# A change to a kernel

A Trainium2 kernel in Tile. Each change is traced through the code before it is run; then its result is given, and at the end why.

## The inputs

From the reference program:

~~~python
D_MODEL = 1024
BATCH = 1
SEQ = 256
DEPTH = 2
GRID_W = 64
CTX_LEN = 256
Q_BLOCK = 128
ROPE_THETA = 10000.0
EPS = 1e-6
NA_HEADS = 4
NA_DH = 64
NA_KH = 8
NA_KW = 16
HY_W = 256
HY_SHORT = 3
HY_BANDS = 16
HY_EMB = 1 + 2 * HY_BANDS
HY_FFN = 64
HY_FAST_DECAY = 0.3
HY_SLOW_DECAY = 1.5
HY_TARGET = 1e-2
GQA_HEADS = 4
GQA_KV = 2
GQA_DH = 64
DIFF_HEADS = 4
DIFF_DH = 32
DIFF_DV = 64
N_BRANCH = 4
BRANCH_W = 256
PEER_HEADS = 8
PEER_NKEYS = 128
PEER_DK = 128
PEER_TOPK = 16
PEER_EXPERTS = PEER_NKEYS * PEER_NKEYS
PEER_CHUNK = 128
NA_W = NA_HEADS * NA_DH
GQA_QW = GQA_HEADS * GQA_DH
GQA_KVW = GQA_KV * GQA_DH
DIFF_QW = DIFF_HEADS * 2 * DIFF_DH
DIFF_VW = DIFF_HEADS * DIFF_DV
_SPLITS = (NA_W, NA_W, NA_W, 3 * HY_W, GQA_QW, GQA_KVW, GQA_KVW, DIFF_QW, DIFF_QW, DIFF_VW, N_BRANCH * D_MODEL)
SPLIT_IDX = tuple(int(s) for s in np.cumsum(_SPLITS)[:-1])
IN_W = int(sum(_SPLITS))
kernel_name = 'hybrid_diffusion_na_hyena_gqa_diff_peer'
~~~

The reference program's inputs, by name, type and shape:

~~~text
x: float32 [1, 256, 1024]
c: float32 [1, 1024]
ctx: float32 [1, 256, 1024]
c_ctx: float32 [1024]
w_mod: float32 [2, 1024, 6144]
b_mod: float32 [2, 6144]
norm1_g: float32 [2, 1024]
norm2_g: float32 [2, 1024]
w_in: float32 [2, 1024, 6912]
na_rpb: float32 [2, 4, 15, 31]
hy_short_w: float32 [2, 3, 768]
hy_short_b: float32 [2, 768]
hy_w1: float32 [2, 33, 64]
hy_b1: float32 [2, 64]
hy_w2: float32 [2, 64, 64]
hy_b2: float32 [2, 64]
hy_w3: float32 [2, 64, 64]
hy_b3: float32 [2, 64]
hy_w4: float32 [2, 64, 512]
hy_freq: float32 [2, 3, 64]
hy_bias: float32 [2, 256]
gqa_qn: float32 [2, 64]
gqa_kn: float32 [2, 64]
diff_lq1: float32 [2, 32]
diff_lk1: float32 [2, 32]
diff_lq2: float32 [2, 32]
diff_lk2: float32 [2, 32]
diff_subln: float32 [2, 64]
w_branch: float32 [2, 4, 256, 1024]
w_out: float32 [2, 1024, 1024]
peer_wq: float32 [2, 1024, 1024]
peer_keys: float32 [2, 8, 2, 128, 64]
peer_u: float32 [2, 16384, 1024]
peer_v: float32 [2, 16384, 1024]
final_g: float32 [1024]
~~~

## The kernel

This version passes the check below. Parts that the changes do not touch are left out, as marked.

~~~python
import math
from contextlib import ExitStack
import numpy as np
import concourse.bass as bass
import concourse.tile as tile
from concourse import mybir
F32 = mybir.dt.float32
F32R = mybir.dt.float32r
U32 = mybir.dt.uint32
I32 = mybir.dt.int32
AF = mybir.ActivationFunctionType
ALU = mybir.AluOpType
AX = mybir.AxisListType
PSUM = bass.MemoryType.PSUM
DRAM = bass.MemoryType.DRAM
P = 128
D = 1024
KD = 8
T = 512
EPS = 1e-6
DEPTH = 2
NU_MOD = 24
NEG = -1e30
TWO_PI = 2.0 * math.pi
C1 = 6.28125
C2 = float(np.float32(TWO_PI - 6.28125))
# ... lines 27 to 32 stand in the diff
CO_C64, CO_S64 = CO_MASK + 256, CO_MASK + 256 + 128
CO_C32, CO_S32 = CO_S64 + 128, CO_S64 + 128 + 64
N_CST = CO_S32 + 64
FO_WIN, FO_ZT, FO_DFT = 0, 1024, 1280
N_FC = FO_DFT + 512
SM_BMOD, SM_G1, SM_G2, SM_FG, SM_SHORT, SM_SUBLN = 0, 48, 56, 64, 72, 96
N_SM = 97
FS_FB, FS_W1, FS_W4 = 0, 6, 6 + 192
# ... lines 41 to 56 stand in the diff
        for i in range(32):
# ... lines 58 to 70 stand in the diff
    c = np.zeros((P, N_CST), f32)
    k = np.zeros((P, N_KEEP), f32)
    x = np.zeros((P, N_FC), f32)
    k[:, CO_ID:CO_ID + 128] = np.eye(P, dtype=f32)
# ... lines 75 to 84 left out
    fwd = np.concatenate([cos, s_nyq], axis=1)
# ... lines 86 to 92 left out
    inv = np.concatenate([ire, iim], axis=0)
# ... lines 94 to 98 left out
    wb = (ww * bands).astype(f32)
# ... lines 100 to 106 left out
    lo = np.clip(col - 8, 0, 48)
# ... lines 108 to 110 left out
    rows, cols = (np.arange(256) // 64).astype(f32), (np.arange(256) % 64).astype(f32)
    for half, oc, os in ((16, CO_C64, CO_S64), (8, CO_C32, CO_S32)):
# ... lines 113 to 119 left out
        c[:, oc:oc + 2 * w4] = np.concatenate(parts_c, 1).reshape(2, P, w4).transpose(1, 0, 2).reshape(P, 2 * w4)
        c[:, os:os + 2 * w4] = np.concatenate(parts_s, 1).reshape(2, P, w4).transpose(1, 0, 2).reshape(P, 2 * w4)
    return k, c, x
def lay_out(i):
    g = {k: np.asarray(v) for k, v in i.items()}
    a = {}
    h = np.concatenate([g['ctx'][0], g['x'][0]], axis=0)
    a['hT'] = h.T.reshape(KD, P, T).transpose(1, 0, 2)
    cc = np.stack([g['c_ctx'], g['c'][0]], axis=1)
    a['cT'] = cc.reshape(KD, P, 2).transpose(1, 0, 2)
    a['cR'] = cc.T
    a['kc'], a['cst'], a['fc'] = constants()
    def cols(w):
        m = w.shape[1] // 128
        return list(w.reshape(KD, P, m, 128).transpose(2, 1, 0, 3).reshape(m, P, 1024))
# ... lines 135 to 150 stand in the diff
            'gate': gates, 'out': cols(g['w_out'][l]), 'wq': cols(g['peer_wq'][l]),
        }
        for k, w in parts.items():
            for m, u in enumerate(w):
                U[l, k, m] = u
        sm = np.zeros((P, N_SM), np.float32)
        sm[:, SM_BMOD:SM_BMOD + 48] = g['b_mod'][l].reshape(48, P).T
        sm[:, SM_G1:SM_G1 + 8] = g['norm1_g'][l].reshape(8, P).T
        sm[:, SM_G2:SM_G2 + 8] = g['norm2_g'][l].reshape(8, P).T
        sm[:, SM_FG:SM_FG + 8] = g['final_g'].reshape(8, P).T
        sw = np.concatenate([g['hy_short_w'][l], g['hy_short_b'][l][None]], axis=0)
        sm[:, SM_SHORT:SM_SHORT + 24] = sw.reshape(4, 6, P).transpose(2, 1, 0).reshape(P, 24)
        sm[:, SM_SUBLN] = np.tile(g['diff_subln'][l], 2)
        SM.append(sm)
        fs = np.zeros((64, N_FS), np.float32)
        fs[:, FS_FB:FS_FB + 3] = g['hy_freq'][l].T
        fs[:, FS_FB + 3:FS_FB + 6] = np.stack([g['hy_b1'][l], g['hy_b2'][l], g['hy_b3'][l]], axis=1)
# ... lines 168 to 170 left out
        fs[:, FS_W4:FS_W4 + 512] = g['hy_w4'][l]
        FS.append(fs)
        RB.append(np.concatenate([g['gqa_qn'][l]] * 4 + [g['gqa_kn'][l]] * 2 + [g['diff_lq1'][l], g['diff_lk1'][l],
# ... lines 174 to 182 stand in the diff
    a['HB'] = np.stack(HB)
    a['keys'] = g['peer_keys'].transpose(0, 2, 4, 1, 3).reshape(DEPTH, P, 1024)
    pad = np.zeros((DEPTH, 4, 15, 127), np.float32)
    pad[..., 48:79] = g['na_rpb'][..., ::-1]
    a['rpb'] = pad
    a['U'] = g['peer_u'].reshape(DEPTH, P, P, KD, P).transpose(0, 2, 4, 3, 1).reshape(DEPTH, P, P, D)
    a['UR'] = g['peer_u'][0]
    a['V'] = g['peer_v'].reshape(DEPTH, P, P, D).transpose(0, 2, 1, 3)
    return {k: np.ascontiguousarray(v) for k, v in a.items()}
def run_all(gen):
    for _ in gen:
        pass
class Filler:
    def __init__(self):
        self.q = []
    def add(self, *gens):
        self.q += gens
    def step(self):
        while self.q:
            try:
                next(self.q[0])
                return True
            except StopIteration:
                self.q.pop(0)
        return False
    def flush(self):
        while self.step():
            pass
    def weave(self, main, per_step):
        due = 0.0
        for _ in main:
            due += per_step
# ... lines 215 to 222 stand in the diff
    keep = ctx.enter_context(tc.tile_pool(name="keep", bufs=1))
    wp = ctx.enter_context(tc.tile_pool(name="wp", bufs=2))
    sml = ctx.enter_context(tc.tile_pool(name="sml", bufs=2))
    psp = ctx.enter_context(tc.tile_pool(name="psp", bufs=1, space=PSUM))
    dr = ctx.enter_context(tc.tile_pool(name="dr", bufs=1, space=DRAM))
    def tap(name, t, c0=0):
        if dbg is not None and name in dbg:
            sp.dma_start(dbg[name][..., c0:], t[..., c0:])
    def mm_tile():
        return psp.tile([P, 512], F32, name="mm", bufs=3)
    def at_tile():
        return psp.tile([P, 512], F32, name="at", bufs=3)
    tick = [0]
    def po_tile():
        tick[0] ^= 1
        return psp.tile([P, 512], F32, name=f"po{tick[0]}")
    order = unit_order()
# ... lines 240 to 258 stand in the diff
            return r
        def split(self, upto):
            while self.split_to < min(upto, len(order)):
# ... lines 262 to 276 stand in the diff
            self.split(self.n + (1 if end else 2))
            if not end:
                self.load(self.n + 3)
            r = self.hl.pop(self.n)
            self.n += 1
            return r
    c0x = ctx.enter_context(ExitStack())
    c0 = c0x.enter_context(tc.tile_pool(name="c0", bufs=1))
    stx = ctx.enter_context(ExitStack())
    start = stx.enter_context(tc.tile_pool(name="start", bufs=1))
    un = Units()
# ... lines 288 to 297 stand in the diff
    s_acc = hT
    ones = keep.tile([P, P], F32, name="ones")
    dve.memset(ones, 1.0)
    epst = keep.tile([P, 1], F32, name="epst")
    dve.memset(epst, EPS)
    act.activation(cT, cT, AF.Silu)
    mods = [keep.tile([P, 48, 2], F32, name=f"mod{l}") for l in range(DEPTH)]
    coefs = [keep.tile([P, 4, KD, 2], F32, name=f"coef{l}") for l in range(DEPTH)]
    SMs = [keep.tile([P, N_SM], F32, name=f"small{l}") for l in range(DEPTH)]
    nh = keep.tile([P, KD, T], F32R, name="nh")
    nl = keep.tile([P, KD, T], F32R, name="nl")
    def transpose(o, i):
        pe.transpose(o, i, ident)
    def mm3(ps, w, x, first, last):
        pe.matmul(ps, w[0], x[0], start=first, stop=False)
        pe.matmul(ps, w[0], x[1], start=False, stop=False)
        pe.matmul(ps, w[1], x[0], start=False, stop=last)
    def rstd_of(dst, raw, inv, m):
        act.activation(dst, raw, AF.Abs_reciprocal_sqrt, bias=epst, scale=inv)
        dve.tensor_scalar(m, raw, inv, EPS, op0=ALU.mult, op1=ALU.add)
# ... lines 318 to 331 stand in the diff
        def sum(self, k):
            pe.matmul(self.ps[:, :self.n], ones, self.sq.pop(k)[:, :self.n], start=(k == 0), stop=(k == KD - 1))
        def result(self):
            n = self.n
            r = self.sqp.tile([P, T], F32, name="n_r", bufs=1)
            rstd_of(r[:, :n], self.ps[:, :n], 1.0 / D, self.sqp.tile([P, T], F32, name="n_t", bufs=1)[:, :n])
            return r
    def norm_apply(r, coef, ia, ib, t0, sqp, tok=None):
        for k in range(KD):
            x = sqp.tile([P, T], F32, name="n_x", bufs=3)
            dve.tensor_tensor(x[:, t0:], hT[:, k, t0:], r[:, :T - t0], op=ALU.mult)
            for s in range(2):
                if 256 * s >= t0:
                    sl = slice(256 * s, 256 * s + 256)
                    act.activation(x[:, sl], x[:, sl], AF.Identity, bias=coef[:, ib, k, s:s + 1],
                                   scale=coef[:, ia, k, s:s + 1])
            if tok is not None:
                if k % 4 == 0:
                    pt = at_tile()
                transpose(pt[:, (k % 4) * 128:(k % 4) * 128 + 128], x[:, :128])
                if k % 4 == 3:
                    act.activation(tok[:, (k - 3) * 128:(k + 1) * 128], pt, AF.Copy)
            act.activation(nh[:, k, t0:], x[:, t0:], AF.Copy)
            dve.tensor_tensor(nl[:, k, t0:], x[:, t0:], nh[:, k, t0:].bitcast(F32), op=ALU.subtract)
    def sine(dst, x, k):
        dve.tensor_scalar(k, x, 1.0 / TWO_PI, MAGIC, op0=ALU.mult, op1=ALU.add)
        dve.tensor_scalar(k, k, MAGIC, None, op0=ALU.subtract)
# ... lines 359 to 361 left out
        act.activation(dst, x, AF.Sin)
    def coef_of(l, u):
        mod, S = mods[l], SMs[l]
        for (o, g, sc, sh) in ((0, SM_G1, 1, 0), (2, SM_G2, 4, 3)):
            if u == 8 * sc + 8:
# ... lines 367 to 398 stand in the diff
    for l in range(DEPTH):
# ... lines 400 to 414 stand in the diff
        q0 = 256 if last else 0
        n = T - q0
        lam_init = 0.8 - 0.6 * math.exp(-0.3 * l)
        S, mod, coef = SMs[l], mods[l], coefs[l]
        with ExitStack() as ex:
            ew = ex.enter_context(tc.tile_pool(name=f"nw{l}", bufs=1))
            if l:
# ... lines 422 to 432 stand in the diff
            un.split(un.n + 1)
            norm_apply(r, coef, 0, 1, 0, ew)
            tap(f"n{l}h", nh.bitcast(F32))
            tap(f"n{l}l", nl.bitcast(F32))
        if l == 0:
            stx.close()
# ... lines 439 to 444 stand in the diff
            cst = mix.tile([P, N_CST], F32, name="cst")
            pool.dma_start(cst, I['cst'])
            spec = mix.tile([P, 5, 256], F32, name="spec")
            def spectra():
                FS, WIN, ZT, hb, fd = k4()[:64, :N_FS], k4(), k1()[:64], k1()[:1], k2()
                pool.dma_start(FS, I['FS'][l])
                pool.dma_start(ZT, I['fc'][:64, FO_ZT:FO_ZT + 256])
                pool.dma_start(WIN, I['fc'][:, FO_WIN:FO_WIN + 1024])
                pool.dma_start(hb, I['HB'][l])
                pool.dma_start(fd, I['fc'][:, FO_DFT:FO_DFT + 512])
                yield
                hs, hx, sk = k1()[:64], k1()[:64], k1()[:64]
# ... lines 457 to 506 left out
            def qk():
                return mix.tile([P, 2, T], F32, name="qk", bufs=4)
            def vt():
                return mix.tile([P, 4, 256], F32, name="v", bufs=3)
            def k4():
                return wk.tile([P, 1024], F32, name="k4", bufs=4)
            def k2():
                return wk.tile([P, 512], F32, name="k2", bufs=6)
            def k1():
                return wk.tile([P, 256], F32, name="k1", bufs=K1)
            LATE, K1 = (2, 8) if l else (2, 5)
            def y_pair():
                return wk.tile([P, 2, T], F32R, name="yh"), wk.tile([P, 2, T], F32R, name="yl")
# ... lines 520 to 523 left out
            def proj_n(ws, tt, ps):
                sl = slice(tt * 128, tt * 128 + 128)
# ... lines 526 to 532 left out
            def proj_na(t):
                for key, t0 in (("q", q0), ("k", 0)):
                    dst = t[key] = qk()
# ... lines 536 to 569 left out
            def proj_gqa(t):
                t["q"], t["k"], t["v"] = qk(), qk(), vt()
                late = []
                for part, nhd in ((0, 4), (1, 2)):
                    dst = t["q"] if part == 0 else t["k"]
                    w = pair('gqa')
                    goff = 0 if part == 0 else 256
                    for tt in range(q0 // 128 if part == 0 else 0, 4):
                        ps = mm_tile()
                        proj_n(w, tt, ps[:, :256])
                        x, sq = k1(), k1()
                        wd = nhd * 64
                        act.activation(x, ps[:, :256], AF.Copy)
                        if part == 1:
                            act.activation(t["v"][:, tt, :128], x[:, 128:], AF.Copy)
                        dve.tensor_tensor(sq[:, :wd], x[:, :wd], x[:, :wd], op=ALU.mult)
# ... lines 586 to 592 stand in the diff
                        if tt >= 2:
                            rope(sq[:, :wd].rearrange("p (h d) -> p h d", d=64), x3, CO_C64, CO_S64, tt - 2, nhd, 16)
                            x = sq
                        if len(late) == LATE:
                            turned(*late.pop(0))
                        late.append((dst, x, tt, nhd // 2))
                        if tt % 2:
                            yield
                for z in late:
                    turned(*z)
                yield
            def proj_diff(t):
# ... lines 605 to 607 left out
                late = []
# ... lines 609 to 652 left out
            def hyena(t, y):
# ... lines 654 to 678 left out
                yh, yl = y["y"] = y_pair()
                for s in range(s0, 2):
                    for c in range(2):
# ... lines 682 to 686 left out
                        sl = slice(s * 256, s * 256 + 256)
# ... lines 688 to 690 left out
            def soft_a(ps, nk, scale, bias=None):
                E = k2()
                st = wk.tile([P, 4], F32, name="at_s", bufs=8)
# ... lines 694 to 717 left out
            def attn(kind, t, y):
                tq, tk, tv = t["q"], t["k"], t["v"]
                yh, yl = y["y"] = y_pair()
                units = [(seg, c, hf, tt) for seg in range(q0 // 256, 2) for c in range(2) for hf in range(2) for tt in range(2)]
                st = {}
# ... lines 723 to 763 left out
                def s3(u):
# ... lines 765 to 774 left out
                    if hf == 1:
                        sl = slice(seg * 256, seg * 256 + 256)
# ... lines 777 to 779 left out
            def diff(t, y):
                dq, dk, dv = t["q"], t["k"], t["v"]
                yh, yl = y["y"] = y_pair()
                units = [(tt, h) for tt in range(q0 // 128, 4) for h in range(4)]
                st = {}
# ... lines 785 to 807 left out
                def s3(u):
                    tt, h = u
                    nk = 256 * (tt // 2 + 1)
                    if h == 0:
                        st["po", tt] = po_tile()
                    po, PT = st["po", tt], st.pop(("PT", u))
# ... lines 814 to 819 left out
                    sq = k1().rearrange("p (h d) -> p h d", d=64)
                    ms = wk.tile([P, 4], F32, name="g_ms")
                    r = wk.tile([P, 4], F32, name="g_r")
# ... lines 823 to 829 stand in the diff
                    tt, h = u
                    if h < 3:
                        return
                    o = st.pop(("o", tt))
                    ps = at_tile()
# ... lines 835 to 838 left out
                    split_to(yh[:, :, tt * 128:(tt + 1) * 128], yl[:, :, tt * 128:(tt + 1) * 128], o2)
                yield from pipeline((s1, s2, s3, s4), units)
            def merge(y, first):
                yh, yl = y["y"]
                for c in range(KD):
                    w = un.next('gate')
                    pg = mm_tile()
                    proj_t(w, pg, q0)
                    sg = k2()
# ... lines 848 to 864 stand in the diff
            def ytap(b, y):
                tap(f"y{l}_{b}h", y["y"][0].bitcast(F32), q0)
                tap(f"y{l}_{b}l", y["y"][1].bitcast(F32), q0)
            fill.add(proj_na(tn))
            fill.weave(spectra(), 0.7)
            fill.flush()
            lam()
            tap(f"naq{l}", tn["q"], q0)
            fill.add(proj_gqa(tg))
            fill.weave(attn("na", tn, ys[0]), 0.35)
            fill.flush()
            tap(f"gq{l}", tg["q"], q0)
            ytap(0, ys[0])
            fill.add(proj_diff(td), merge(ys[0], True))
# ... lines 879 to 897 left out
            up = px.enter_context(tc.tile_pool(name=f"up{l}", bufs=1))
            mtok = None if last else up.tile([P, D], F32, name="mtok")
            with ExitStack() as ex:
                ew = ex.enter_context(tc.tile_pool(name=f"ew2{l}", bufs=2))
                rm = Rms(q0, ew)
                for c in range(KD):
                    w = un.next('out')
                    ps = mm_tile()
                    proj_t(w, ps, q0)
                    if c > 0:
                        rm.sum(c - 1)
                    for s in range(q0 // 256, 2):
                        sl = slice(s * 256, s * 256 + 256)
                        dve.scalar_tensor_tensor(hT[:, c, sl], ps[:, sl], mod[:, 16 + c, s:s + 1], hT[:, c, sl],
                                                 op0=ALU.mult, op1=ALU.add)
# ... lines 913 to 919 stand in the diff
        d0 = q0 + NG * 128
        nd = T - d0
        ND = nd // 128
        NB = nd // 32
        ne, own = NE[l], NE_OWN[l]
        gd = dr.tile([4, NB, P, 32, 32], F32, name=f"gd{l}")
# ... lines 926 to 932 stand in the diff
            return eng.tensor_tensor(lo, r, h.bitcast(F32), op=ALU.subtract)
# ... lines 934 to 941 stand in the diff
            if j >= P:
                return
            w = us.pop(j)
            ps = po_tile()
            for k in range(KD):
                sl = slice(k * 128, k * 128 + 128)
                mm3(ps[:, :nd], (w[0][:, sl], w[1][:, sl]), (nh[:, k, d0:], nl[:, k, d0:]), k == 0, k == KD - 1)
            z = free.pop(0)
# ... lines 950 to 963 left out
        def early(upto):
            while nu[0] < upto:
                u_next()
                yield
        gabuf = up.tile([P, own, nd], F32, name="ga")
        free = list(range(ne))
# ... lines 970 to 980 stand in the diff
                    if e < P:
                        q.append(rows())
                        pool.indirect_dma_start(out=q[-1], out_offset=None, in_=tab,
                                                in_offset=bass.IndirectOffsetOnAxis(ap=gix[:, p, e:e + 1], axis=0))
                    if e < 2:
                        continue
                    e -= 2
                    g = q.pop(0)
                    if p == 0:
                        dve.scalar_tensor_tensor(g, g, 1.0, mtok, op0=ALU.mult, op1=ALU.mult, accum_out=dot[:, e:e + 1])
                    elif e == 0:
                        dve.tensor_scalar(acc, g, dot[:, e:e + 1], None, op0=ALU.mult)
                    else:
                        dve.scalar_tensor_tensor(acc, g, dot[:, e:e + 1], acc, op0=ALU.mult, op1=ALU.add)
                    yield
# ... lines 996 to 1001 stand in the diff
                    transpose(ps[:, k * 128:(k + 1) * 128], acc[:, (4 * h + k) * 128:(4 * h + k + 1) * 128])
                for k in range(4):
                    c = 4 * h + k
                    dve.scalar_tensor_tensor(hT[:, c, :128], ps[:, k * 128:(k + 1) * 128], mod[:, 40 + c, 0:1],
                                             hT[:, c, :128], op0=ALU.mult, op1=ALU.add)
                yield
# ... lines 1008 to 1013 stand in the diff
            iT = tk.tile([P, nd], F32, name="iT")
            jT = tk.tile([P, nd], F32, name="jT")
            gT = tk.tile([P, nd], F32, name="gT")
            KEYS = tk.tile([P, 1024], F32, name="keys")
            pool.dma_start(KEYS, I['keys'][l])
            rep = tk.tile([P, 256], F32, name="rep")
            bits = tk.tile([P, 16], U32, name="bits")
            dve.memset(bits, 15)
            def top16(v, ix, x):
                nn = x.shape[-1]
# ... lines 1024 to 1053 left out
            gp = tx.enter_context(tc.tile_pool(name=f"gp{l}", bufs=2))
# ... lines 1055 to 1057 left out
            def select(i):
# ... lines 1059 to 1075 left out
                sl = gp.tile([P, 2, 8, 16], U32, name="sl", bufs=1)
# ... lines 1077 to 1157 left out
            def both(a, b, na):
                live = True
                for _ in b:
                    for _ in range(na):
                        if live:
                            live = next(a, 0) is None
                    yield
                run_all(a)
# ... lines 1166 to 1168 left out
            def routing():
                first = range(NG, NG + 2)
                for u in range(0, 8, 2):
# ... lines 1172 to 1180 stand in the diff
                for i in range(NG + 1, NT):
                    more = lists((i + 1,), range(8)) if i + 1 < NT else iter(())
                    yield from both(scatter(i - 1, (0,2)), chain(select(i), more), 2)
                end = scatter(NT - 1, (0, 2, 4))
# ... lines 1185 to 1191 stand in the diff
                    yield from select(0)
            for _ in routing():
                fill.step()
            fill.flush()
        with ExitStack() as dx:
            dp = dx.enter_context(tc.tile_pool(name=f"dp{l}", bufs=3))
            accs = [[mm_tile(), at_tile()] for i in range(ND)]
            vs, Ws, G4, vr = {}, {}, {}, {}
            if last:
                fin = dx.enter_context(tc.tile_pool(name="fin", bufs=1))
            def load_v(j):
                if j < P:
                    vr[j] = dp.tile([P, D], F32, name="vr", bufs=2) if j else v0[0]
                    sp.dma_start(vr[j], I['V'][l, j])
# ... lines 1206 to 1210 left out
            def split_v(j):
                if j >= P:
                    return
                if j:
                    h, lo = dp.tile([P, D], F32R, name="vh"), dp.tile([P, D], F32R, name="vl")
                else:
                    h, lo = [x.bitcast(F32R) for x in v0[1:]]
                vs[j] = (h, lo)
                return halves(h, lo, vr.pop(j))
            def gate(j):
                if j >= P:
                    return
                z, ga = gas.pop(j)
                if z < own:
                    free.insert(0, z)
                elif j < 50:
                    free.append(z)
                g = G4[j // 4][:, :, j % 4, :]
                gv = ga.rearrange("p (b t) -> p b t", t=32)
                dve.tensor_tensor(gv, gv, g, op=ALU.mult)
                h = dp.tile([P, nd], F32R, name="Wh", bufs=4)
# ... lines 1232 to 1244 stand in the diff
            load_g(0)
            load_v(1)
            gate(0)
            for j in range(P):
                load_v(j + 2)
                load_g(j + 4)
# ... lines 1251 to 1265 stand in the diff
                    rws = fin.tile([P, 2, D], F32, name="rws")
                    wide = fin.tile([P, 2, P], F32, name="wide", bufs=1)
                    for q in range(2):
                        for hf in range(2):
                            for k in range(4):
                                c = 4 * hf + k
                                col = mod[:, 40 + c, 1:2] if q == 0 else S[:, SM_FG + c:SM_FG + c + 1]
                                dve.tensor_copy(wide[:, k % 2], col.to_broadcast([P, P]))
                                pe.matmul(scr[0][:, k * 128:(k + 1) * 128], wide[:, k % 2], ident, start=True, stop=True)
                                transpose(scr[1][:, k * 128:(k + 1) * 128], hT[:, c, 256 + q * 128:384 + q * 128])
# ... lines 1276 to 1282 stand in the diff
                for i in range(ND):
                    for h in range(2):
                        act.activation(at[i][:, h * 512:(h + 1) * 512], accs[i][h], AF.Copy)
                for c in range(KD):
                    ps = po_tile()
                    for i in range(ND):
                        transpose(ps[:, i * 128:(i + 1) * 128], at[i][:, c * 128:(c + 1) * 128])
                    for s, a, b in ((0, d0, 256), (1, 256, T)):
                        dve.scalar_tensor_tensor(hT[:, c, a:b], ps[:, a - d0:b - d0], mod[:, 40 + c, s:s + 1], hT[:, c, a:b],
                                                 op0=ALU.mult, op1=ALU.add)
            else:
                st = fin.tile([P, 2, 4], F32, name="fst")
                for i in range(2):
                    o = fin.tile([P, D], F32, name="o_out", bufs=2)
                    for h in range(2):
# ... lines 1298 to 1311 stand in the diff
    laid = lay_out(inputs)
    nc = _bacc.Bacc("TRN2", target_bir_lowering=False, num_devices=1)
    arrays, aps = {}, {}
    for name in _INS:
        arrays[f"in_{name}_dram"] = laid[name]
        aps[name] = nc.dram_tensor(f"in_{name}_dram", laid[name].shape, F32, kind="ExternalInput").ap()
    out = nc.dram_tensor("out_0_dram", (1, 256, D), F32, kind="ExternalOutput").ap()
# ... lines 1319 to 1323 left out
~~~

## The check

Each version is built for the chip and then run in the instruction-level simulator with its race detector on. The run must end, and the outputs must be finite and agree with the reference within bounds. A version can fail by a data race, a semaphore race, a deadlock, NaN or inf, wrong values, a read of memory that it has not written, or a refusal by the build. The simulator fills memory that was never written with NaN and refuses most reads of bytes that still belong to an earlier tile. Tile gives a tile its slot at its first write; tiles of one tag take their slots in the order in which the code first writes them, while other ready work may be reordered; a deadlock over slots is found when the kernel is built.

## Change 1, to the kernel above

~~~diff
--- before.py
+++ after.py
@@ -27,6 +27,7 @@
 C3 = float(np.float32(TWO_PI - 6.28125 - float(np.float32(TWO_PI - 6.28125))))
 MAGIC = 12582912.0
 PI_LO = 3.1415925
+RSQRT_BITS = 1597463007.0
 CO_ID, CO_IOTA, N_KEEP = 0, 128, 256
 CO_DFT, CO_IDFT = 0, 1024
 CO_MASK = CO_IDFT + 1024
@@ -41,16 +42,12 @@
 N_FS = FS_W4 + 512
 RB_QK, RB_LAM = 0, 384
 N_RB = 512
-N_MOD, N_MOD1 = 48, 16
-MOD1 = ((0, 8), (8, 32), (32, 40), (40, 48))
+N_MOD, N_MOD1, N_MOD2 = 48, 16, 48
 BRANCHES = (0, 2, 3, 1)
-UW = 1280
+LATE_MOD = [(1, 'modr', u) for u in range(N_MOD)] + [(0, 'modr', u) for u in range(N_MOD2, N_MOD)]
 def unit_order():
-    mod1 = lambda p: [(1, 'mod', u) for u in range(*MOD1[p])]
-    o = [(0, 'mod', u) for u in range(N_MOD1)]
+    o = []
     for l in range(DEPTH):
-        if l:
-            o += mod1(2)
         o += [(l, 'na', i) for i in range(6)]
         o += [(l, 'gqa', i) for i in range(4)]
         o += [(l, 'dif', i) for i in range(6)]
@@ -58,13 +55,12 @@
             if i == 8:
                 o += [(l, 'hyn', i) for i in range(6)]
             o += [(l, 'gate', i)]
-            if l == 0:
+            if l == 0 and N_MOD1 + i < N_MOD2:
                 o += [(0, 'modr', N_MOD1 + i)]
         o += [(l, 'out', i) for i in range(8)]
-        o += mod1(3 if l else 0)
         o += [(l, 'wq', i) for i in range(8)]
         if l == 0:
-            o += mod1(1)
+            o += LATE_MOD
     return o
 def constants():
     f32 = np.float32
@@ -135,16 +131,17 @@
     def rows(w):
         m = w.shape[1] // 256
         return list(w.reshape(2, 4, P, m, 256).transpose(3, 0, 2, 1, 4).reshape(2 * m, P, 1024))
-    U, SM, FS, RB, HB = {}, [], [], [], []
+    U, SM, FS, RB, HB, WB = {}, [], [], [], [], []
     for l in range(DEPTH):
         wi = g['w_in'][l]
         gq = [wi[:, 1536 + 64 * hh:1600 + 64 * hh] for hh in (0, 2, 1, 3)]
-        gates = []
+        gates, wbr = [], []
         for b in BRANCHES:
-            wb = g['w_branch'][l, b].reshape(2, P, 8, 128).transpose(2, 1, 0, 3).reshape(8, P, 256)
-            gates += [np.concatenate(z, axis=1) for z in zip(cols(wi[:, 2816 + D * b:2816 + D * (b + 1)]), wb)]
+            wbr.append(g['w_branch'][l, b].reshape(2, P, 8, 128).transpose(2, 1, 0, 3).reshape(8, P, 256))
+            gates += cols(wi[:, 2816 + D * b:2816 + D * (b + 1)])
+        WB.append(np.concatenate(wbr))
         parts = {
-            'mod': cols(g['w_mod'][l]), 'modr': list(g['w_mod'][l].T.reshape(48, P, D)), 'na': cols(wi[:, 0:512]) + rows(wi[:, 512:768]),
+            'modr': list(g['w_mod'][l].T.reshape(48, P, D)), 'na': cols(wi[:, 0:512]) + rows(wi[:, 512:768]),
             'gqa': rows(np.concatenate(gq + [wi[:, 1792:2048]], axis=1)),
             'dif': rows(np.concatenate([wi[:, 2560:2816], wi[:, 2048:2560]], axis=1)),
             'hyn': cols(np.concatenate([wi[:, 1024:1536], wi[:, 768:1024]], axis=1)),
@@ -174,9 +171,10 @@
                                  g['diff_lq2'][l], g['diff_lk2'][l]]))
         HB.append(g['hy_bias'][l][None])
     order = unit_order()
-    a['W'] = np.zeros((len(order), P, UW), np.float32)
-    for m, k in enumerate(order):
-        a['W'][m, :, :U[k].shape[1]] = U[k]
+    a['W'] = np.stack([U[k] for k in order])
+    a['WB'] = np.stack(WB)
+    m0 = cols(g['w_mod'][0])
+    a['W0'] = np.stack([m0[u] for k in range(0, KD, 2) for u in (k, k + 1, KD + k, KD + k + 1)])
     a['SM'] = np.stack(SM)
     a['FS'] = np.stack(FS)
     a['RB'] = np.stack(RB)
@@ -215,8 +213,9 @@
             while due >= 1.0:
                 self.step()
                 due -= 1.0
-NE_OWN = (5, 20)
-NE = (15, 36)
+NE_OWN = (10, 20)
+NE = (20, 36)
+TAIL = 3
 def body(ctx, tc, I, out, dbg=None):
     nc = tc.nc
     pe, act, dve, pool, sp = nc.tensor, nc.scalar, nc.vector, nc.gpsimd, nc.sync
@@ -240,19 +239,18 @@
     class Units:
         def __init__(self):
             self.n = self.loaded = self.split_to = 0
-            self.raw, self.hl = {}, {}
+            self.raw, self.hl, self.wb = {}, {}, {}
         def load(self, upto):
             while self.loaded < min(upto, len(order)):
                 m = self.loaded
-                w = UW if order[m][1] == 'gate' else 1024
-                if order[m][:2] == (0, 'mod'):
-                    self.raw[m] = start.tile([P, D], F32, name="mw", bufs=8)
-                else:
-                    self.raw[m] = wp.tile([P, UW], F32, name="wraw", bufs=3)[:, :w]
-                sp.dma_start(self.raw[m], I['W'][m][:, :w])
+                self.raw[m] = wp.tile([P, D], F32, name="wraw", bufs=3)
+                sp.dma_start(self.raw[m], I['W'][m])
+                if order[m][1] == 'gate':
+                    self.wb[m] = self.wbp.tile([P, 256], F32, name="wbraw", bufs=3)
+                    sp.dma_start(self.wb[m], I['WB'][order[m][0], order[m][2]])
                 self.loaded += 1
         def plain(self, kind):
-            assert order[self.n][1] == kind and kind[:3] == 'mod'
+            assert order[self.n][1] == kind == 'modr'
             self.load(self.n + 3)
             r = self.raw.pop(self.n)
             self.n += 1
@@ -262,15 +260,20 @@
                 m = self.split_to
                 self.load(m + 1)
                 self.split_to += 1
-                if order[m][1][:3] == 'mod':
+                if order[m][1] == 'modr':
                     continue
                 r = self.raw.pop(m)
-                w = r.shape[-1]
-                h = wp.tile([P, UW], F32R, name="wh", bufs=3)[:, :w]
-                lo = wp.tile([P, UW], F32R, name="wl", bufs=3)[:, :w]
+                h = wp.tile([P, D], F32R, name="wh", bufs=3)
+                lo = wp.tile([P, D], F32R, name="wl", bufs=3)
                 act.activation(h, r, AF.Copy)
                 (pool if order[m][1] == 'wq' else dve).tensor_tensor(lo, r, h.bitcast(F32), op=ALU.subtract)
                 self.hl[m] = (h, lo)
+                if order[m][1] == 'gate':
+                    r = self.wb.pop(m)
+                    h, lo = [self.wbp.tile([P, 256], F32R, name=f"wb{x}", bufs=3) for x in range(2)]
+                    act.activation(h, r, AF.Copy)
+                    dve.tensor_tensor(lo, r, h.bitcast(F32), op=ALU.subtract)
+                    self.hl[m] += (h, lo)
         def next(self, kind):
             assert order[self.n][1] == kind, (order[self.n], kind)
             end = kind == 'wq' and order[self.n][2] == 7
@@ -288,10 +291,14 @@
     fill = Filler()
     cT = keep.tile([P, KD, 2], F32, name="cT")
     sp.dma_start(cT, I['cT'])
-    un.load(1)
+    w0 = {}
+    def load_w0(g):
+        for m in range(4 * g, 4 * g + 4):
+            w0[m] = start.tile([P, D], F32, name="mw", bufs=8)
+            sp.dma_start(w0[m], I['W0'][m])
+    load_w0(0)
     kc = keep.tile([P, N_KEEP], F32, name="kc")
     pool.dma_start(kc, I['kc'])
-    un.load(2)
     ident = kc[:, CO_ID:CO_ID + 128]
     iota = kc[:, CO_IOTA:CO_IOTA + 128]
     hT = keep.tile([P, KD, T], F32, name="hT")
@@ -318,14 +325,25 @@
         dve.tensor_tensor(m, m, dst, op=ALU.mult)
         dve.scalar_tensor_tensor(m, m, -0.5, dst, op0=ALU.mult, op1=ALU.mult)
         dve.scalar_tensor_tensor(dst, m, 1.5, dst, op0=ALU.add, op1=ALU.mult)
+    def rstd_small(dst, raw, inv, m, t):
+        dve.tensor_scalar(m, raw, inv, EPS, op0=ALU.mult, op1=ALU.add)
+        dve.tensor_scalar(t.bitcast(U32), m.bitcast(U32), 1, None, op0=ALU.logical_shift_right)
+        dve.tensor_scalar(dst.bitcast(U32), t.bitcast(U32), -1.0, RSQRT_BITS, op0=ALU.mult, op1=ALU.add)
+        for _ in range(3):
+            dve.tensor_tensor(t, dst, dst, op=ALU.mult)
+            dve.scalar_tensor_tensor(t, t, -0.5, m, op0=ALU.mult, op1=ALU.mult)
+            dve.scalar_tensor_tensor(dst, t, 1.5, dst, op0=ALU.add, op1=ALU.mult)
     def split_to(h, lo, src):
         dve.tensor_copy(h, src)
         dve.tensor_tensor(lo, src, h.bitcast(F32), op=ALU.subtract)
+    def table_for_rstd():
+        act.activation(sml.tile([P, 1], F32, name="early"), epst, AF.Abs_reciprocal_sqrt)
     class Rms:
         def __init__(self, t0, sqp):
             self.t0, self.n, self.sqp, self.k = t0, T - t0, sqp, 0
             self.ps = po_tile()
             self.sq = {}
+            table_for_rstd()
         def square(self, k):
             self.sq[k] = self.sqp.tile([P, T], F32, name="n_sq", bufs=3)
             act.activation(self.sq[k][:, :self.n], hT[:, k, self.t0:], AF.Square)
@@ -367,32 +385,10 @@
                 dve.scalar_tensor_tensor(coefs[l][:, o], mod[:, sc * 8:sc * 8 + 8], 1.0,
                                          S[:, g:g + 8][:, :, None].to_broadcast([P, 8, 2]), op0=ALU.add, op1=ALU.mult)
                 dve.tensor_copy(coefs[l][:, o + 1], mod[:, sh * 8:sh * 8 + 8])
-    def adaln(l, u0, u1):
+    def adaln_row(l, u, w, crow, junk):
         mod, S = mods[l], SMs[l]
-        for u4 in range(u0, u1, 4):
-            ps = mm_tile()
-            m = min(4, u1 - u4)
-            for u in range(u4, u4 + m):
-                w = un.plain('mod')
-                for k in range(KD):
-                    pe.matmul(ps[:2, (u - u4) * 128:(u - u4) * 128 + 128], cT[:, k, :], w[:, k * 128:(k + 1) * 128],
-                              start=(k == 0), stop=(k == KD - 1))
-                if u % 2:
-                    yield
-            row = sml.tile([2, 512], F32, name="row", bufs=2)
-            act.activation(row[:, :m * 128], ps[:2, :m * 128], AF.Copy)
-            pt = mm_tile()
-            for j in range(m):
-                pe.transpose(pt[:, 2 * j:2 * j + 2], row[:, j * 128:(j + 1) * 128], ident[:2, :2])
-            dve.tensor_tensor(mod[:, u4:u4 + m], pt[:, :2 * m].rearrange("p (j s) -> p j s", s=2),
-                              S[:, SM_BMOD + u4:SM_BMOD + u4 + m][:, :, None].to_broadcast([P, m, 2]), op=ALU.add)
-            coef_of(l, u4 + m)
-        yield
-    def adaln_row(l, u, crow, junk):
-        mod, S = mods[l], SMs[l]
-        w = un.plain('modr')
         for s in range(2):
-            dve.scalar_tensor_tensor(w if s else junk, w, 1.0, crow[:, s], op0=ALU.mult, op1=ALU.mult,
+            dve.scalar_tensor_tensor(w if s else junk, w, 1.0, crow[s], op0=ALU.mult, op1=ALU.mult,
                                      accum_out=mod[:, u, s:s + 1])
         dve.tensor_scalar(mod[:, u], mod[:, u], S[:, SM_BMOD + u:SM_BMOD + u + 1], None, op0=ALU.add)
         coef_of(l, u + 1)
@@ -400,15 +396,41 @@
         pool.dma_start(SMs[l], I['SM'][l])
     for k in range(KD):
         sp.dma_start(hT[:, k], I['hT'][:, k])
-        if k % 2:
-            un.load(un.loaded + 1)
-    un.load(N_MOD1 + 2)
+    for g in range(1, 4):
+        load_w0(g)
+        un.load(g)
     crow = c0.tile([P, 2, D], F32, name="crow")
     junk = c0.tile([P, D], F32, name="junk")
     sp.dma_start(crow, bass.AP(tensor=I['cR'].tensor, offset=I['cR'].offset, ap=[[0, P], [D, 2], [1, D]]))
     for s in range(2):
         act.activation(crow[:, s], crow[:, s], AF.Silu)
-    fill.add(adaln(0, 0, N_MOD1))
+    crow_d = dr.tile([P, 2, D], F32, name="crow_d")
+    sp.dma_start(crow_d, crow)
+    def adaln_first():
+        halves = lambda x: x.rearrange("p (a k) s -> p a k s", a=2)
+        S, coef = SMs[0], coefs[0]
+        for g in range(4):
+            ps = mm_tile()
+            for m in range(4):
+                w = w0.pop(4 * g + m)
+                for k in range(KD):
+                    pe.matmul(ps[:2, m * 128:m * 128 + 128], cT[:, k, :], w[:, k * 128:(k + 1) * 128],
+                              start=(k == 0), stop=(k == KD - 1))
+            row = sml.tile([2, 512], F32, name="row", bufs=2)
+            act.activation(row, ps[:2], AF.Copy)
+            pt = at_tile()
+            for m in range(4):
+                pe.transpose(pt[:, 2 * m:2 * m + 2], row[:, m * 128:(m + 1) * 128], ident[:2, :2])
+            v = slice(2 * g, 2 * g + 2)
+            m2 = halves(mods[0][:, :N_MOD1])[:, :, v]
+            dve.tensor_tensor(m2, pt[:, :8].rearrange("p (a k s) -> p a k s", a=2, k=2),
+                              S[:, SM_BMOD:SM_BMOD + 16].rearrange("p (a k) -> p a k", a=2)[:, :, v][..., None].to_broadcast([P, 2, 2, 2]),
+                              op=ALU.add)
+            dve.scalar_tensor_tensor(coef[:, 0, v], m2[:, 1], 1.0, S[:, SM_G1 + 2 * g:SM_G1 + 2 * g + 2][:, :, None].to_broadcast([P, 2, 2]),
+                                     op0=ALU.add, op1=ALU.mult)
+            dve.tensor_copy(coef[:, 1, v], m2[:, 0])
+            yield
+    fill.add(adaln_first())
     h_src = I['hT']
     for l in range(DEPTH):
         last = l == DEPTH - 1
@@ -422,11 +444,9 @@
                 h_src = dr.tile([P, KD, T], F32, name="hspill")
                 sp.dma_start(h_src, hT)
             rm = Rms(0, ew)
-            if l:
-                fill.add(adaln(1, *MOD1[2]))
+            fill.step()
             for k in range(KD):
                 rm.square(k)
-                fill.step()
                 rm.sum(k)
             r = rm.result()
             fill.flush()
@@ -439,6 +459,7 @@
         with ExitStack() as mx:
             mix = mx.enter_context(tc.tile_pool(name=f"mix{l}", bufs=1))
             wk = mx.enter_context(tc.tile_pool(name=f"wk{l}", bufs=2))
+            un.wbp = mix
             R = mix.tile([P, N_RB], F32, name="rows")
             rb = I['RB'][l]
             pool.dma_start(R, bass.AP(tensor=rb.tensor, offset=rb.offset, ap=[[0, P], [1, N_RB]]))
@@ -586,7 +607,7 @@
                         ms = wk.tile([P, 4], F32, name="g_ms")
                         r = wk.tile([P, 4], F32, name="g_r")
                         dve.tensor_reduce(ms[:, :nhd], sq[:, :wd].rearrange("p (h d) -> p h d", d=64), axis=AX.X, op=ALU.add)
-                        rstd_of(r[:, :nhd], ms[:, :nhd], 1.0 / 64, wk.tile([P, 4], F32, name="g_t")[:, :nhd])
+                        rstd_small(r[:, :nhd], ms[:, :nhd], 1.0 / 64, *[wk.tile([P, 4], F32, name=f"g_t{z}")[:, :nhd] for z in range(2)])
                         x3 = x[:, :wd].rearrange("p (h d) -> p h d", d=64)
                         dve.tensor_tensor(x3, x3, r[:, :nhd][:, :, None].to_broadcast([P, nhd, 64]), op=ALU.mult)
                         dve.tensor_tensor(x[:, :wd], x[:, :wd], R[:, goff:goff + wd], op=ALU.mult)
@@ -823,7 +844,7 @@
                     act.activation(o, po[:, :256].rearrange("p (h d) -> p h d", d=64), AF.Copy)
                     dve.tensor_tensor(sq, o, o, op=ALU.mult)
                     dve.tensor_reduce(ms, sq, axis=AX.X, op=ALU.add)
-                    rstd_of(r, ms, 1.0 / 64, wk.tile([P, 4], F32, name="g_t"))
+                    rstd_small(r, ms, 1.0 / 64, *[wk.tile([P, 4], F32, name=f"g_t{z}") for z in range(2)])
                     dve.tensor_tensor(o, o, r[:, :, None].to_broadcast([P, 4, 64]), op=ALU.mult)
                     st["o", tt] = o
                 def s4(u):
@@ -848,17 +869,19 @@
                     act.activation(sg[:, q0:], pg[:, q0:], AF.Sigmoid)
                     pp = mm_tile()
                     for k in range(2):
-                        o = slice(1024 + k * 128, 1152 + k * 128)
-                        mm3(pp[:, q0:], (w[0][:, o], w[1][:, o]), (yh[:, k, q0:], yl[:, k, q0:]), k == 0, k == 1)
+                        o = slice(k * 128, k * 128 + 128)
+                        mm3(pp[:, q0:], (w[2][:, o], w[3][:, o]), (yh[:, k, q0:], yl[:, k, q0:]), k == 0, k == 1)
                     if first:
                         dve.tensor_tensor(s_acc[:, c, q0:], sg[:, q0:], pp[:, q0:], op=ALU.mult)
                     else:
                         dve.tensor_tensor(sg[:, q0:], sg[:, q0:], pp[:, q0:], op=ALU.mult)
                         dve.tensor_tensor(s_acc[:, c, q0:], s_acc[:, c, q0:], sg[:, q0:], op=ALU.add)
-                    if l == 0:
-                        adaln_row(0, mod_next[0], crow, junk)
+                    if order[un.n][1] == 'modr':
+                        adaln_row(0, mod_next[0], un.plain('modr'), (crow[:, 0], crow[:, 1]), junk)
                         mod_next[0] += 1
-                    yield
+                    if c % 2:
+                        yield
+                        yield
             mod_next = [N_MOD1]
             tn, tg, td, th = {}, {}, {}, {}
             ys = [{} for _ in range(4)]
@@ -913,7 +936,6 @@
                     rm.square(c)
                 rm.sum(KD - 1)
                 tap(f"hmid{l}", hT)
-                run_all(adaln(1, *MOD1[3 if last else 0]))
                 norm_apply(rm.result(), coef, 2, 3, q0, ew, mtok)
         NT = n // 128
         NG = 0 if last else 1
@@ -926,7 +948,7 @@
         us, ur, gas = {}, {}, {}
         def load_u(j):
             if j < P:
-                ur[j] = wp.tile([P, UW], F32, name="wraw", bufs=3)[:, :D]
+                ur[j] = wp.tile([P, D], F32, name="wraw", bufs=3)
                 sp.dma_start(ur[j], I['U'][l, j])
         def halves(h, lo, r, eng=dve):
             act.activation(h, r, AF.Copy)
@@ -934,8 +956,8 @@
         def split_u(j):
             if j >= P:
                 return
-            h = wp.tile([P, UW], F32R, name="wh", bufs=3)[:, :D]
-            lo = wp.tile([P, UW], F32R, name="wl", bufs=3)[:, :D]
+            h = wp.tile([P, D], F32R, name="wh", bufs=3)
+            lo = wp.tile([P, D], F32R, name="wl", bufs=3)
             halves(h, lo, ur.pop(j), pool if j < own else dve)
             us[j] = (h, lo)
         def u_mm(j):
@@ -970,11 +992,11 @@
         h2 = dr.tile([P, KD, T], F32, name=f"h2_{l}")
         sp.dma_start(h2, hT)
         hflat = hT.rearrange("p k t -> p (k t)")
+        hT_back = []
         def gather():
             rows = lambda: up.tile([P, D], F32, name="grow", bufs=3)
             gix, gw = gsel
             dot = up.tile([P, P], F32, name="gdot")
-            acc = up.tile([P, D], F32, name="gacc")
             for p, tab in ((0, I['UR']), (1, I['V'][l].rearrange("j i d -> (j i) d"))):
                 q = []
                 for e in range(P + 2):
@@ -996,6 +1018,7 @@
                 if p == 0:
                     act.activation(dot, dot, AF.Gelu)
                     dve.tensor_tensor(dot, dot, gw, op=ALU.mult)
+            assert hT_back
             for h in range(2):
                 ps = po_tile()
                 for k in range(4):
@@ -1008,6 +1031,7 @@
         gsel = None
         if NG:
             gsel = up.tile([P, 2, P], I32, name="gix"), up.tile([P, P], F32, name="gw")
+            acc = up.tile([P, D], F32, name="gacc")
         gath = gather() if NG else iter(())
         with ExitStack() as tx:
             tk = tx.enter_context(tc.tile_pool(name=f"tk{l}", bufs=1))
@@ -1172,9 +1196,6 @@
                     queries(u)
                     queries(u + 1)
                     if u == 6:
-                        if not last:
-                            un.load(un.n + 2)
-                            fill.add(adaln(l + 1, *MOD1[1]))
                         fill.add(early(own))
                     yield from lists(first, (u, u + 1))
                 yield from select(NG)
@@ -1185,7 +1206,7 @@
                 others = lists((0,), range(8)) if NG else iter(())
                 for z, _ in enumerate(end):
                     next(others, 0)
-                    if z == 4:
+                    if z == 8:
                         fill.add(early(ne))
                     yield
                 if NG:
@@ -1232,13 +1253,30 @@
                 lo = dp.tile([P, nd], F32R, name="Wl", bufs=4)
                 halves(h, lo, ga)
                 Ws[j] = (h, lo)
-            def v_mm(j):
-                v, w = vs.pop(j), Ws.pop(j)
-                for i in range(ND):
+            def v_mm(js, i, hs):
+                for j in js:
+                    v, w = vs[j], Ws[j]
                     for a, b in ((0, 0), (0, 1), (1, 0)):
-                        for h in range(2):
+                        for h in hs:
                             pe.matmul(accs[i][h], w[a][:, i * 128:(i + 1) * 128], v[b][:, h * 512:(h + 1) * 512],
                                       start=j == 0 and a + b == 0, stop=j == P - 1 and a == 1)
+            def mod_rows():
+                junk = dp.tile([P, D], F32, name="junk", bufs=1)
+                for s, x in enumerate((mtok, acc)):
+                    sp.dma_start(x, crow_d[:, s])
+                q = []
+                for m in range(len(LATE_MOD) + 2):
+                    if m < len(LATE_MOD):
+                        assert order[un.n] == LATE_MOD[m]
+                        q.append(up.tile([P, D], F32, name="grow", bufs=3))
+                        sp.dma_start(q[-1], I['W'][un.n])
+                        un.n += 1
+                        un.loaded = un.split_to = un.n
+                    if m >= 2:
+                        ml, _, u = LATE_MOD[m - 2]
+                        adaln_row(ml, u, q.pop(0), (mtok, acc), junk)
+                        yield
+            mrows = mod_rows() if not last else iter(())
             v0 = [up.tile([P, D], F32, name="grow", bufs=3) for _ in range(3)]
             load_v(0)
             split_v(0)
@@ -1251,15 +1289,16 @@
                 while nu[0] < min(P, j + own + (ne - own) * max(0, 64 - j) // 64) and free:
                     u_next()
                 gate(j + 1)
-                if j == 100:
+                if j == 80:
                     assert all(z < own for z, _ in gas.values())
                     sp.dma_start(hT[:, :, q0:], h2[:, :, q0:])
+                    hT_back.append(j)
                 late = split_v(j + 1)
-                v_mm(j)
-                if NG and j < P - 1:
-                    with tc.issue_after(late.ins):
-                        for _ in range(3 if j % 4 == 0 else 2):
-                            next(gath, 0)
+                if j < P - TAIL:
+                    for i in range(ND):
+                        v_mm((j,), i, range(2))
+                if last and j == 116:
+                    table_for_rstd()
                 if last and j == 108:
                     scr = [mm_tile(), at_tile()]
                     htok = fin.tile([P, 2, D], F32, name="htok")
@@ -1276,7 +1315,26 @@
                             sl = slice(hf * 512, hf * 512 + 512)
                             act.activation(rws[:, q, sl], scr[0], AF.Copy)
                             act.activation(htok[:, q, sl], scr[1], AF.Copy)
+                if NG and j < P - 1:
+                    with tc.issue_after(late.ins):
+                        for _ in range(2 + (j % 4 > 0)):
+                            if next(gath, 0) is not None:
+                                break
+                        else:
+                            continue
+                        for _ in range(2):
+                            next(mrows, 0)
+            end = range(P - TAIL, P)
+            if last:
+                v_mm(end, 0, range(2))
+                for h in range(2):
+                    v_mm(end, 1, (h,))
+            else:
+                for h in range(2):
+                    for i in range(ND):
+                        v_mm(end, i, (h,))
             run_all(gath)
+            run_all(mrows)
             if not last:
                 un.load(un.n + 2)
                 at = [up.tile([P, D], F32, name="grow", bufs=3) for i in range(ND)]
@@ -1298,14 +1356,17 @@
                         sl = slice(h * 512, h * 512 + 512)
                         dve.tensor_tensor(o[:, sl], accs[i][h], rws[:, 0, sl], op=ALU.mult)
                         dve.tensor_tensor(htok[:, i, sl], htok[:, i, sl], o[:, sl], op=ALU.add)
-                    act.activation(o, htok[:, i], AF.Square, accum_out=st[:, i, 0:1])
+                        act.activation(o[:, sl], htok[:, i, sl], AF.Square, accum_out=st[:, i, h:h + 1])
+                    dve.tensor_tensor(st[:, i, 0:1], st[:, i, 0:1], st[:, i, 1:2], op=ALU.add)
                     rstd_of(st[:, i, 3:4], st[:, i, 0:1], 1.0 / D, st[:, i, 2:3])
-                    dve.scalar_tensor_tensor(o, htok[:, i], st[:, i, 3:4], rws[:, 1], op0=ALU.mult, op1=ALU.mult)
-                    sp.dma_start(out[0, i * 128:(i + 1) * 128, :], o)
+                    for h in range(2):
+                        sl = slice(h * 512, h * 512 + 512)
+                        dve.scalar_tensor_tensor(o[:, sl], htok[:, i, sl], st[:, i, 3:4], rws[:, 1, sl], op0=ALU.mult, op1=ALU.mult)
+                        sp.dma_start(out[0, i * 128:(i + 1) * 128, sl], o[:, sl])
         px.close()
         tap(f"mod{l}", mod)
         tap(f"hout{l}", hT)
-_INS = ['hT', 'cT', 'cR', 'kc', 'cst', 'fc', 'W', 'SM', 'FS', 'RB', 'HB', 'keys', 'rpb', 'U', 'UR', 'V']
+_INS = ['hT', 'cT', 'cR', 'kc', 'cst', 'fc', 'W', 'WB', 'W0', 'SM', 'FS', 'RB', 'HB', 'keys', 'rpb', 'U', 'UR', 'V']
 def kernel(**inputs):
     import concourse.bacc as _bacc
     from concourse.bass_utils import run_bass_kernel_spmd as _run
~~~

### Trace

1. Hunks in order.
   - RSQRT_BITS is added. The unit order loses 'mod' and ends layer 0 with LATE_MOD. UW is dropped, and arrays WB and W0 are new.
   - NE_OWN, NE and TAIL are set.
   - `Units` uses 1024-wide tiles, with tags wbraw, wb0 and wb1 in `wbp`.
   - `load_w0` and the mw tag (8 slots) are added.
   - `rstd_small` and `table_for_rstd` are added.
   - `adaln` is replaced by `adaln_first`, and `crow_d` is a new DRAM tile.
   - merge reads w[2] and w[3].
   - `acc` is hoisted, `hT_back` is added, and the reload of hT moves from j=100 to j=80.
   - `v_mm` is reshaped with a tail, and `mod_rows` is added.
   - The final norm is split in halves.

2. Unit order. N_MOD2 is 48, so i=0..31 gives 16+i = 16..47, all below 48: 32 layer-0 rows, as merge consumes them (4 branches × 8). LATE_MOD is then 48 rows of layer 1 plus an empty range. `W` needs equal widths: gates are now plain `cols` of 1024 and the rest are 1024, so `np.stack` holds. `I['WB'][l, i]` has i in 0..31 in BRANCHES order, matching `np.concatenate(wbr)`.

3. `un.wbp`. Does a gate load come before `un.wbp = mix`? Early loads are `un.load(1..3)`: na 0..2. In layer 1 `un.load(un.n + 2)` reaches na only. Sixteen units precede the first gate and are consumed inside mix. The last gates are consumed before mix closes, and 'out' units use wp. For consecutive gates in layer 1, `load(n+3)` keeps raws n..n+2 and `split(n+2)` keeps pairs n and n+1; three slots suffice.

4. Tail of wq in layer 0. At wq 6, `self.load(self.n + 3)` loads wq 6, wq 7 and LATE_MOD[0] into a wraw slot that is never popped. Does it hold a slot for ever? A release depends on the tile's accessors, and the only one is that DMA, so the slot returns. `mod_rows` starts with un.n at LATE_MOD[0]; its assert holds, it loads the row again into grow, and it sets `un.loaded = un.split_to = un.n`. After 48 rows un.n is na 0 of layer 1.

5. `adaln_first`. For g, W0 holds units 2g, 2g+1, 8+2g, 9+2g. `pt[:, 2m:2m+2]` in order (a k s) gives a=0 shift and a=1 scale. `m2[:, 1]` feeds coef 0 with G1 and `m2[:, 0]` feeds coef 1. Shapes are [P,2,2,2], three free dims. In one PSUM bank four groups run one after another; a later start clears bits, not data, by the Trainium skill's page on PSUM, and finished groups are not added to again. Slots: 16 mw writes over 8 slots; tiles 8..11 wait for the matmuls of g=0, which need only cT and w0. The crow Silu is traced before the row copies, but ready work may pass it, so no fixed cycle exists. Layer-0 coefs 2 and 3 come from rows 24..39 in merge.

6. `rstd_small`. `m` is positive through EPS. The shift acts on U32 bits; the next line computes 1597463007 − x in fp32, about 2^30, rounded to at most 128, a relative seed error far below the 3% of the method. Three Newton steps give about 2e-3, 5e-6, then fp32 level. All operands are [P, ≤4] in SBUF; t and m are separate tags g_t0 and g_t1. Values hold.

7. Slots of `ga`. Foreign slots live in hT: (20−10)·384 = 3840 ≤ 4096 for layer 0, (36−20)·256 = 4096 for layer 1. Could one be live at j=80? Own slots go to the front of `free`, so a foreign one is taken only with all own slots busy. Layer 1: outstanding after filling is 19 + 16(64−j)//64, needing 21, so j ≤ 56 and nu = 78; index 77 is gated at j=76. Layer 0: 9 + 10(64−j)//64 ≥ 11 needs j ≤ 51, index 62. The assert at j=80 passes.

8. `assert hT_back`. gather yields 128+128 times before it. The loop steps 2,3,3,3 per four j: through j=91, 253; j=92, 255; j=93, 258. The assert is thus reached at j=93, after 80. At j=94 `next` returns 0, the loop breaks, and mrows advances two per j for j=94..126: 66 ≥ 48.

9. `mod_rows` buffers. mtok and acc are overwritten by DMA from crow_d after gather's last read; both are tracked tiles, and `crow_d` was written after Silu. Does `acc` resolve? It is bound under `if NG` before gather runs. grow: three rows are held at m=2, then row 0 is consumed; three slots, and v0 and the gather rows are released by then. `coef_of(1, u+1)` at 16 and 40 finds its columns filled. Layer 1 reads mods[1] only later.

10. `v_mm` tail. v and W of 125..127 stay live: vh and vl have 3 slots (pool default), Wh and Wl have 4. v125..v127 replace v122..v124, whose matmuls are issued inside the loop. Start fires at j=0, a+b=0, per bank; stop at j=127. Each bank still sees j in order. Layer 0 uses six banks plus po0 and po1; layer 1 four plus scr two. The final reads are of other banks than those still written, and Tile serialises the rest.

11. Final norm. Columns 0 and 1 receive the two half sums, column 0 their sum, 2 the scratch, 3 the result. Both output halves are stored.

12. Space. wp loses 9·1024 = 9216 bytes and mix gains 9·1024 = 9216; wk and sml grow by a few small tiles. In layer 0, up gains 5·1536 = 7680 and dp gains junk 4096, against 9216: +2560 there. The totals cannot be formed from the printed lines. `proj_t`, which now gets a 4-tuple for gates, is left out; so is the yield count of `scatter`, but a missed `early(ne)` only leaves filling to the main loop.

13. Weighing. Nothing traced fails. The riskiest new access is the overwrite of mtok and acc by `mod_rows`, closed by `if next(gath, 0) is not None: break`, which starts it only after gather ends, with tile tracking ordering the DMA. Residual risk is space and `proj_t`. The version is expected to pass.

Verdict before the run: it passes the check (chance of passing: 80 in 100).

### Result

The version passed the check.

## Why change 1 passed

A near version read memory that it had not written, or went out of bounds:

~~~text
RuntimeError: Attempt to read data for sbuf tensor mod0_93 (id: 15) accessed memory that's uninitialized
~~~

From that version to this one:

~~~diff
--- before.py
+++ after.py
@@ -43,5 +43,5 @@
 RB_QK, RB_LAM = 0, 384
 N_RB = 512
-N_MOD, N_MOD1, N_MOD2 = 48, 16, 40
+N_MOD, N_MOD1, N_MOD2 = 48, 16, 48
 BRANCHES = (0, 2, 3, 1)
 LATE_MOD = [(1, 'modr', u) for u in range(N_MOD)] + [(0, 'modr', u) for u in range(N_MOD2, N_MOD)]
~~~

The easiest place to break was the time at which the last eight modulation columns of layer 0 are filled. The end of `gather` reads `mod[:, 40 + c, 0:1]`, and the `hT` update after the V loop reads `mod[:, 40 + c, s:s + 1]`.

With `N_MOD2` at 48, `if l == 0 and N_MOD1 + i < N_MOD2` places rows 16 to 47 after the 32 gates. `merge` consumes one whenever `order[un.n][1] == 'modr'`, so `mods[0]` is complete before the experts begin. The second half of `LATE_MOD` is then empty.

In the near version the value is 40. Rows 40 to 47 of layer 0 leave `merge` and go to the end of `LATE_MOD`, behind 48 layer-1 rows. `mod_rows` is first stepped only when `next(gath, 0)` finds `gather` exhausted, or by `run_all(mrows)` after `run_all(gath)`. `gather` therefore always reads columns 40 to 47 before `adaln_row` writes them.

The message names `mod0_93` as uninitialized. It does not name the reader; `gather`'s update is the likely one, being first in the code. The rule, that such a read needs an earlier write, comes from the check and the message.

On a chip. No chip run of this version is shown, and a pass in the simulator leaves that open.

The trace in hindsight. Step 2 decided it: rows 16..47 are all consumed in `merge`, which leaves the layer-0 part of `LATE_MOD` empty. No step tied those rows to the reads of `mod[:, 40 + c, ...]`. Step 5 follows only rows 24..39 into the coefs, and step 13 names the overwrite of `mtok` and `acc` as the riskiest access.

Step 3 is false where it says "`load(n+3)` keeps raws n..n+2": `split` has already popped n and n+1, so only raw n+2 remains. Three slots still suffice.

Step 1 is false where it says that the mw tag with 8 slots is added: the removed branch of `Units.load` already wrote `start.tile([P, D], F32, name="mw", bufs=8)`, and the change only moves it to `load_w0`. Step 4 is loose: at wq 6 `self.load(self.n + 3)` newly loads only `LATE_MOD[0]`, since earlier calls had loaded wq 6 and wq 7.

Step 12 left open the space total, the left-out `proj_t` with its 4-tuple and the yields of `scatter`; the pass settles the first two for the build and the simulator, and shows that the third does no harm there.

To carry over. When computation of table columns is deferred to a generator that starts after another one ends, check every column that the earlier generator reads against the rows deferred, here 40 to 47 of `mods[0]`.
